# A change to a kernel

A Trainium2 kernel in Tile. Each change is traced through the code before it is run; then its result is given, and at the end why.

## The inputs

From the reference program:

~~~python
D_MODEL = 1024
BATCH = 1
SEQ = 512
DEPTH = 2
GRID_W = 64
CTX_LEN = 256
N_MOD = 9
D_FF = 2816
DEEPNORM_ALPHA = (2.0 * DEPTH) ** 0.25
DEEPNORM_BETA = (8.0 * DEPTH) ** -0.25
LN_EPS = 1e-6
GLA_HEADS = 4
GLA_DK = 32
GLA_DV = 64
GLA_GATE_RANK = 16
GLA_GATE_TAU = 16.0
GLA_CHUNK = 64
GLA_W = GLA_HEADS * GLA_DV
SWA_Q_HEADS = 8
SWA_KV_HEADS = 2
SWA_HEAD_DIM = 64
SWA_WINDOW = 128
SWA_BLOCK = 128
SWA_W = SWA_Q_HEADS * SWA_HEAD_DIM
ROPE_BASE = 10000.0
RWKV_HEADS = 4
RWKV_N = 64
RWKV_DECAY_RANK = 64
RWKV_A_RANK = 64
RWKV_GATE_RANK = 128
RWKV_GN_EPS = 64e-5
RWKV_W = RWKV_HEADS * RWKV_N
RWKV_SIZES = (RWKV_W, RWKV_W, RWKV_W, RWKV_DECAY_RANK, RWKV_DECAY_RANK,
              RWKV_A_RANK, RWKV_A_RANK, RWKV_GATE_RANK)
RWKV_IN = 3 * RWKV_W + 2 * RWKV_DECAY_RANK + 2 * RWKV_A_RANK + RWKV_GATE_RANK
D_IN = (2 * GLA_HEADS * GLA_DK + 2 * GLA_W + 2 * GLA_GATE_RANK
        + SWA_W + 2 * SWA_KV_HEADS * SWA_HEAD_DIM + RWKV_IN)
~~~

The reference program's inputs, by name, type and shape:

~~~text
x: float32 [1, 512, 1024]
c: float32 [1, 1024]
ctx: float32 [1, 256, 1024]
c_ctx: float32 [1024]
w_ada: float32 [2, 1024, 9216]
b_ada: float32 [2, 9216]
ffn1_wg: float32 [2, 1024, 2816]
ffn1_wu: float32 [2, 1024, 2816]
ffn1_wd: float32 [2, 2816, 1024]
ffn2_wg: float32 [2, 1024, 2816]
ffn2_wu: float32 [2, 1024, 2816]
ffn2_wd: float32 [2, 2816, 1024]
ln_g: float32 [2, 3, 1024]
ln_b: float32 [2, 3, 1024]
w_in: float32 [2, 1024, 2720]
w_out: float32 [2, 1024, 1024]
gla_gate_up: float32 [2, 2, 16, 128]
gla_gate_bias: float32 [2, 2, 128]
gla_norm_g: float32 [2, 256]
swa_sink: float32 [2, 8]
rwkv_mu: float32 [2, 1152]
rwkv_w0: float32 [2, 2, 256]
rwkv_w_up: float32 [2, 2, 64, 256]
rwkv_a0: float32 [2, 2, 256]
rwkv_a_up: float32 [2, 2, 64, 256]
rwkv_g_up: float32 [2, 128, 256]
rwkv_k_k: float32 [2, 256]
rwkv_k_a: float32 [2, 256]
rwkv_r_k: float32 [2, 4, 64]
rwkv_gn_g: float32 [2, 256]
rwkv_gn_b: float32 [2, 256]
~~~

## The kernel

This version passes the check below. Parts that the changes do not touch are left out, as marked.

~~~python
import math
from contextlib import ExitStack
import numpy as np
import concourse.bass as bass
import concourse.tile as tile
from concourse import mybir
F32 = mybir.dt.float32
BF16 = mybir.dt.bfloat16
F32R = mybir.dt.float32r
U32 = mybir.dt.uint32
AF = mybir.ActivationFunctionType
ALU = mybir.AluOpType
PSUM = bass.MemoryType.PSUM
DRAM = bass.MemoryType.DRAM
P = 128
D = 1024
KT = D // P
NX = 512
NC = 256
NT = NX + NC
DEPTH = 2
DFF = 2816
FT = DFF // P
GROUPS = (0, 4, 8, 12, 16, 19, 22)
GMAX = 5
NMOD = 9
ALPHA = (2.0 * DEPTH) ** 0.25
LN_EPS = 1e-6
GN_EPS = 64e-5
C0 = math.exp(-0.5)
TAU = 16.0
NEG = -1.0e30
V_BADA = 0
V_LNG = 72
V_LNB = 96
V_GB = 120
V_NG = 122
V_MU = 124
V_W0 = 133
V_A0 = 137
V_KK = 141
V_KA = 143
V_RK = 145
V_GG = 147
V_GNB = 149
V_SINK = 151
NV = 159
T_RW = 0
T_GQ = 9
T_GK = 10
T_GV = 11
T_GG = 13
T_SQ = 15
T_SK = 19
T_SV = 20
class Stream:
    def __init__(self, name, idx, n, side):
        self.name, self.idx, self.n, self.side = name, idx, n, side
        self.nb, self.nch, self.nseg = n // P, n // 32, n // 256
        self.alpha = None
X = Stream("x", 0, NX, "left")
C = Stream("c", 1, NC, "right")
def _consts():
# ... lines 64 to 104 left out
    c["i16"] = np.tile(np.eye(16, dtype=f)[None], (P, 1, 1))
# ... lines 106 to 143 left out
CONSTS = _consts()
class K:
    def __init__(self, ctx, tc, ins, out):
        self.ctx, self.tc, self.nc, self.ins, self.out = ctx, tc, tc.nc, ins, out
    def pool(self, es, name, side=None, bufs=1):
        return es.enter_context(self.tc.tile_pool(name=name, bufs=bufs, side=side))
    def setup(self):
        tc, nc, ctx = self.tc, self.nc, self.ctx
        self.cp = self.pool(ctx, "cp")
        self.wpool = {"m": (self.pool(ctx, "wm"), 2, 2)}
        self.stp = self.pool(ctx, "stp")
        self.open_psum(1, 3, 1)
        self.dp = ctx.enter_context(tc.tile_pool(name="dp", bufs=1, space=DRAM))
        X.up = self.pool(ctx, "upx")
        self.ces = ExitStack()
        C.up = self.pool(self.ces, "upc", "right")
        cc = self.cp.tile([P, KT, 2], F32, name="cc")
        nc.scalar.dma_start(cc, self.ins["cc"])
        self.sc = self.cp.tile([P, KT, 38], F32, name="sc")
        nc.vector.memset(self.sc, 0.0)
# ... lines 164 to 167 left out
        for l in range(DEPTH):
            v = self.cp.tile([P, NV], F32, name=f"vec{l}")
            nc.scalar.dma_start(v, self.ins["vec"][l])
            self.vec.append(v)
            self.ms.append([self.cp.tile([P, KT, 2], F32, name=f"ms{l}_{i}") for i in range(NMOD)])
            d = self.cp.tile([P, 34], F32, name=f"dv{l}")
# ... lines 174 to 179 left out
            nc.vector.tensor_scalar(d[:, 20:22], v[:, V_GB:V_GB + 2], -1.0, None, ALU.mult)
            self.dv.append(d)
        with ExitStack() as es:
            self.load_consts(self.pool(es, "tmp"), ("ones_s",))
            self.ones_r = self.cp.tile([P, P], F32R, name="ones_r")
            self.nc.scalar.activation(self.ones_r, self.c["ones_s"], AF.Copy)
        self.load_consts(self.cp, ("ident", "idp", "ones_m", "b64", "hm", "hs", "hq"))
        self.eps = self.cp.tile([P, 2], F32, name="eps")
        nc.vector.memset(self.eps[:, 0:1], LN_EPS)
        nc.vector.memset(self.eps[:, 1:2], GN_EPS)
        self.nsplit = 0
        self.nada, self.tail, self.pre = 8, None, {}
        self.wnames = []
        self.im1 = {s.name: [self.dp.tile([16, 4160], F32, name=f"im1{s.name}{i}") for i in range(2)] for s in (X, C)}
        self.im2 = {s.name: [self.dp.tile([16, 4160], F32, name=f"im2{s.name}{i}") for i in range(2)] for s in (X, C)}
        self.nbatch = 0
        self.rsd = [self.dp.tile([P, NX], F32, name=f"rsd{l}") for l in range(DEPTH)]
        self.spill = {(s.name, l): self.dp.tile([P, KT, s.n], F32, name=f"spill{s.name}{l}")
                      for s in (X, C) for l in range(DEPTH)}
    def load_consts(self, pool, names):
        for n in names:
            t = pool.tile(list(CONSTS[n].shape), F32, name=f"c_{n}")
            self.nc.scalar.dma_start(t, self.ins[f"c_{n}"])
            self.c[n] = t
    def open_psum(self, ln, mm, mi):
        self.pes = ExitStack()
        self.nbank = {"ln": ln, "mm": mm, "mi": mi}
        self.pm = self.psum_pool(self.pes, f"pm{mm}")
    def psum_pool(self, es, name):
        return es.enter_context(self.tc.tile_pool(name=name, bufs=1, space=PSUM))
    def pln(self, name):
        return self.pm.tile([P, 512], F32, name=name, tag="ln", bufs=self.nbank["ln"])
    def pmm(self, name):
        return self.pm.tile([P, 512], F32, name=name, tag="mm", bufs=self.nbank["mm"])
    def weights(self, es, s, raw, n):
        self.wpool["f"] = (self.pool(es, f"wf{s.name}{len(self.wnames)}", s.side), raw, n)
        self.wnames.append(0)
    def work_pool(self, es, s, name):
        pool = self.pool(es, name, s.side)
        self.load_consts(pool, ("eg",))
        s.eg = self.c["eg"]
        return pool
    def dump(self, name, t, n):
        pass
    def mark(self, name):
        pass
    def ada_chunk(self, l, ch):
# ... lines 227 to 231 left out
        ps = self.ada_ps
        for qt in range(4):
            w = self.wpool["f"][0].tile([P, 2, 256], F32, name=f"wa{l}_{ch}_{qt}", tag="wada", bufs=self.nada)
            nc.sync.dma_start(w, self.ins["ada"][l, ch, qt])
            for x in range(2):
                k = 2 * qt + x
                g = k % 4
                nc.tensor.matmul(ps[32 * g:32 * g + 32, :256], self.sc[:, k, 6 - 2 * cc:38 - 2 * cc], w[:, x, :],
                                 start=cc == 0 and k < 4, stop=cc == 3 and k >= 4)
        if cc < 3:
            return
        r = self.wpool["f"][0].tile([P, 2, 256], F32, name=f"adr{l}_{i}", tag="wada", bufs=self.nada)[:, 0]
        nc.vector.tensor_copy(r, ps[:, :256])
        def tail():
            for j in range(2):
                nc.tensor.matmul(ps[:, 256 + 8 * j:264 + 8 * j], r[:, j * P:(j + 1) * P], self.c["sel"],
                                 start=True, stop=True)
            b = self.vec[l][:, V_BADA + 8 * i:V_BADA + 8 * i + 8].rearrange("p (a j) -> p a j", j=2)
            nc.vector.tensor_tensor(self.ms[l][i].rearrange("p (a j) s -> p a j s", j=2),
                                    ps[:, 256:272].rearrange("p (j a s) -> p a j s", j=2, s=2),
                                    b.unsqueeze(3).to_broadcast([P, 4, 2, 2]), ALU.add)
        self.tail = tail
    def ada_tail(self):
        if self.tail is not None:
            t, self.tail = self.tail, None
            t()
    def ada_some(self, n):
        self.credit += n
        while self.credit >= 1 and self.pending:
            self.credit -= 1
            self.ada_chunk(*self.pending.pop(0))
    def ada_need(self, l, i):
        while any(x[0] < l or (x[0] == l and x[1] // 4 <= i) for x in self.pending):
            self.ada_chunk(*self.pending.pop(0))
        while self.pending and self.pending[0][1] % 4:
            self.ada_chunk(*self.pending.pop(0))
        self.ada_tail()
    def load_split(self, ap, k0, n, name, lane):
        nc = self.nc
        wp, nr, nw = self.wpool[lane]
        raw = wp.tile([P, 4, P], F32, name=f"r_{name}", tag="raw", bufs=nr)
        nc.sync.dma_start(raw[:, :n], ap[:, k0:k0 + n])
        hi = wp.tile([P, 4, P], F32R, name=f"h_{name}", tag="whi", bufs=nw)
        lo = wp.tile([P, 4, P], F32R, name=f"l_{name}", tag="wlo", bufs=nw)
        nc.scalar.activation(hi[:, :n], raw[:, :n], AF.Copy)
        self.nsplit += 1
        e = nc.vector if self.nsplit % 2 else nc.gpsimd
        e.tensor_tensor(lo[:, :n], raw[:, :n], hi[:, :n].bitcast(F32), ALU.subtract)
        return hi, lo
    def step(self, n):
        return 4 if n % 4 == 0 or n > 6 else (n + 1) // 2 if n > 4 else n
    def prefetch(self, ap, n, name, lane):
        step = self.step(n)
        for k0 in range(0, n, step):
            self.pre[name, k0] = self.load_split(ap, k0, min(step, n - k0), f"{name}_{k0}", lane)
    def products(self, outs, mh, ml, n, N, lane="f"):
        step = self.step(n)
        for k0 in range(0, n, step):
            w = min(step, n - k0)
            ws = [self.pre.pop((name, k0), None) or self.load_split(ap, k0, w, f"{name}_{k0}", lane) for _, ap, name in outs]
            for k in range(w):
                kk = k0 + k
                for (ps, _, _), (hi, lo) in zip(outs, ws):
                    for a, (wt, mv) in enumerate(((hi, mh), (lo, mh), (hi, ml))):
                        self.nc.tensor.matmul(ps[:, :N], wt[:, k, :], mv[kk][:, :N],
                                              start=kk == 0 and a == 0, stop=kk == n - 1 and a == 2)
    def product(self, ps, ap, mh, ml, n, N, name, lane="f"):
        nc = self.nc
        step = self.step(n)
        for k0 in range(0, n, step):
            w = min(step, n - k0)
            hi, lo = self.pre.pop((name, k0), None) or self.load_split(ap, k0, w, f"{name}_{k0}", lane)
            for k in range(w):
                for a, (wt, mv) in enumerate(((hi, mh), (hi, ml), (lo, mh))):
                    kk = k0 + k
                    nc.tensor.matmul(ps[:, :N], wt[:, k, :], mv[kk][:, :N],
                                     start=kk == 0 and a == 0, stop=kk == n - 1 and a == 2)
    def split(self, hi, lo, src):
        self.nc.scalar.activation(hi, src, AF.Copy)
        self.nc.gpsimd.tensor_tensor(lo, src, hi.bitcast(F32), ALU.subtract)
    def new_u(self, s, nm):
        s.uh = [s.up.tile([P, s.n], F32R, name=f"uh{s.name}{k}_{nm}", tag=f"uh{k}") for k in range(KT)]
        s.ul = [s.up.tile([P, s.n], F32R, name=f"ul{s.name}{k}_{nm}", tag=f"ul{k}") for k in range(KT)]
    def mod_vectors(self, s, l, i, ln):
        nc = self.nc
        nm = f"{s.name}{l}_{i}"
        sh, sc = self.ms[l][3 * i][:, :, s.idx], self.ms[l][3 * i + 1][:, :, s.idx]
        A = self.cp.tile([P, KT], F32, name=f"A{nm}", tag="mvA", bufs=3)
        B = self.cp.tile([P, KT], F32, name=f"B{nm}", tag="mvB", bufs=3)
# ... lines 321 to 331 left out
    def gate_vector(self, s, l, i):
        g = self.cp.tile([P, KT], F32, name=f"gt{s.name}{l}_{i}", tag="gt", bufs=3)
        self.nc.vector.tensor_scalar(g, self.ms[l][3 * i + 2][:, :, s.idx], 1.0 if i == 1 else 0.5, None, ALU.mult)
        return g
    def modulate(self, s, j, t, A, B, pool):
        nc = self.nc
        uf = pool.tile([P, s.n], F32, name="uf", tag="uf", bufs=2)
        nc.vector.tensor_scalar(uf, t, A[:, j:j + 1], B[:, j:j + 1], ALU.mult, ALU.add)
        self.split(s.uh[j], s.ul[j], uf)
    def ffn(self, s, l, f, pool, r, between=0, pmm=None, beside=False):
        nc = self.nc
        pmm = pmm or self.pmm
        i = 0 if f == 0 else 2
        n = s.n
        gt = None
        if f == 0 and l == 0:
            s.alpha = None
        self.mark(f"ffn{s.name}{l}{f}")
        H = {}
        def hidden(m):
            nm = f"{s.name}{l}{f}_{m}"
            if m == 0:
                pg, pu = pmm("pg" + nm), pmm("pu" + nm)
                self.products([(pg, self.ins["wg"][f, l, m], "g" + nm), (pu, self.ins["wu"][f, l, m], "u" + nm)],
                              s.uh, s.ul, KT, n)
            else:
                pg = pmm("pg" + nm)
                self.product(pg, self.ins["wg"][f, l, m], s.uh, s.ul, KT, n, "g" + nm)
                pu = pmm("pu" + nm)
                self.product(pu, self.ins["wu"][f, l, m], s.uh, s.ul, KT, n, "u" + nm)
            sg = pool.tile([P, n], F32, name="sg" + nm, tag="sg", bufs=2)
            if beside:
                nc.scalar.activation(sg, pg[:, :n], AF.Tanh, scale=0.5)
                nc.vector.scalar_tensor_tensor(sg, sg, 1.0, pg[:, :n], ALU.add, ALU.mult)
                nc.vector.scalar_tensor_tensor(sg, sg, 0.5, pu[:, :n], ALU.mult, ALU.mult)
            else:
                nc.scalar.activation(sg, pg[:, :n], AF.Silu)
                nc.vector.tensor_tensor(sg, sg, pu[:, :n], ALU.mult)
            h = pool.tile([P, n], F32R, name="hh" + nm, tag="hh", bufs=GMAX)
            hlo = pool.tile([P, n], F32R, name="hl" + nm, tag="hl", bufs=GMAX)
            self.split(h, hlo, sg)
            H[m] = h, hlo
            for j in range(2 * m, min(2 * m + 2, KT)):
                if s.alpha is not None:
                    s.alpha(j)
            self.ada_some(between)
        hidden(0)
        for gi, (k0, k1) in enumerate(zip(GROUPS[:-1], GROUPS[1:])):
            for m in range(k0 + 1, min(k1 + 1, FT)):
                hidden(m)
            if gt is None:
                self.ada_need(l, 3 * i + 2)
                gt = self.gate_vector(s, l, i)
            if k1 == FT:
                self.ada_need(l, 0)
            hh, hl = zip(*(H.pop(m) for m in range(k0, k1)))
            for j in range(KT):
                py = pmm(f"py{s.name}{l}{f}_{gi}_{j}")
                self.product(py, self.ins["wd"][f, l, j, :, k0:k1], hh, hl, k1 - k0, n, f"d{s.name}{l}{f}_{gi}_{j}")
                nc.vector.scalar_tensor_tensor(r[j], py[:, :n], gt[:, j:j + 1], r[j], ALU.mult, ALU.add)
                if gi == len(GROUPS) - 3:
# ... lines 393 to 395 left out
    def ln_shift(self, s, j, r, pool):
        nc = self.nc
        n = s.n
        if j == 0:
            s.shift = pool.tile([P, n], F32, name="shift", tag="shift")
            ps = self.pln("shift")
            h = pool.tile([P, n], F32R, name="shr", tag="uf", bufs=2)
            nc.scalar.activation(h, r[0], AF.Copy)
            nc.tensor.matmul(ps[:, :n], self.ones_r, h, start=True, stop=True)
            nc.scalar.activation(s.shift, ps[:, :n], AF.Copy)
        nc.gpsimd.tensor_tensor(r[j], r[j], s.shift, ALU.subtract)
    def ln_stat(self, s, j, r, pool):
        nc = self.nc
        n = s.n
        if j == 0:
            s.acc1 = pool.tile([P, n], F32, name="acc1", tag="sg", bufs=2)
            s.acc2 = pool.tile([P, n], F32, name="acc2", tag="sg", bufs=2)
# ... lines 413 to 415 left out
        s.sq = pool.tile([P, n], F32, name="sq", tag="uf", bufs=2)
# ... lines 417 to 421 left out
        if j == KT - 4:
            t = self.cp.tile([P, 1], F32, name="sqt", tag="sqt")
            nc.scalar.activation(t, s.acc2[:, 0:1], AF.Sqrt)
    def ln_apply(self, s, r, pool):
        nc = self.nc
        n = s.n
        self.mark("ln" + s.name)
        q = n // 4
        sv = self.pln("lnst"), self.pmm("lnsq")
        def stat(a, t, start, stop):
            for g in range(4):
                nc.tensor.matmul(sv[a][32 * g:32 * g + 32, :q], self.c["ones_m"], t[:, g * q:(g + 1) * q],
                                 start=start, stop=stop)
        def spread(ps, t):
            for g in range(4):
                nc.tensor.matmul(ps[:, g * q:(g + 1) * q], s.eg[:, g, :], t, start=True, stop=True)
        stat(0, s.acc1, True, False)
        stat(0, r[KT - 2], False, False)
        stat(1, s.acc2, True, False)
        stat(0, r[KT - 1], False, True)
        stat(1, s.sq, False, True)
        ms = pool.tile([P, 3, q], F32, name="lnms", tag="uf", bufs=2)
        nc.vector.tensor_copy(ms[:, 0], sv[0][:, :q])
        nc.scalar.activation(ms[:, 2], sv[0][:, :q], AF.Square)
        nc.vector.tensor_tensor(ms[:, 1], sv[1][:, :q], ms[:, 2], ALU.subtract)
        nc.scalar.activation(ms[:, 1], ms[:, 1], AF.Sqrt, bias=self.eps[:, 0:1])
        nc.vector.reciprocal(ms[:, 2], ms[:, 1])
        mean, rs = s.shift, pool.tile([P, n], F32, name="lnrs", tag="uf", bufs=2)
        mb = self.pmm("lnm")
        spread(mb, ms[:, 0])
        nc.scalar.activation(mean, mb[:, :n], AF.Copy)
        b = self.pln("lnb")
        spread(b, ms[:, 2])
        nc.scalar.activation(rs, b[:, :n], AF.Copy)
        for j in range(3, KT):
            nc.gpsimd.tensor_tensor(r[j], r[j], mean, ALU.subtract)
        return mean, rs
    def ln_next(self, s, l, i, ln, r, pool, rdst=None):
        nc = self.nc
        self.ada_need(l, 3 * i + 1)
        A, B = self.mod_vectors(s, l, i, ln)
        ll, li = ln
        ag = self.cp.tile([P, 2, KT], F32, name=f"ag{s.name}{l}_{i}", tag="agx" if s is X and i == 1 else "ag", bufs=1 if s is X and i == 1 else 3)
# ... lines 465 to 467 left out
        if i == 1:
            self.prefetch(self.ins["win"][l, 6], KT, f"i{s.name}{l}_6", "m")
        else:
            f = i // 2
            for w, x in (("wg", "g"), ("wu", "u")):
                self.prefetch(self.ins[w][f, l, 0], KT, f"{x}{s.name}{l}{f}_0", "f")
        mean, rs = self.ln_apply(s, r, pool)
        for j in range(KT):
            hi, lo = s.uh[j], s.ul[j]
            if j < 3:
                nc.vector.tensor_tensor(r[j], r[j], mean, ALU.subtract)
            t = pool.tile([P, s.n], F32, name="ut", tag="hh", bufs=GMAX)
            nc.vector.scalar_tensor_tensor(t, r[j], A[:, j:j + 1], rs, ALU.mult, ALU.mult)
            if j in (2, 5):
                nc.scalar.activation(t, t, AF.Identity, bias=B[:, j:j + 1])
                self.split(hi, lo, t)
            else:
                nc.scalar.activation(hi, t, AF.Identity, bias=B[:, j:j + 1])
                last = nc.vector.scalar_tensor_tensor(lo, t, B[:, j:j + 1], hi.bitcast(F32), ALU.add, ALU.subtract)
        def alpha(j):
            nc.vector.scalar_tensor_tensor(r[j], r[j], ag[:, 0, j:j + 1], rs, ALU.mult, ALU.mult)
            nc.scalar.activation(r[j], r[j], AF.Identity, bias=ag[:, 1, j:j + 1])
        if rdst is None:
            s.alpha = alpha
# ... lines 492 to 496 left out
        else:
            with self.tc.issue_after(last.ins):
                for j in range(KT):
                    alpha(j)
                    nc.scalar.dma_start(rdst[:, j, :], r[j])
    def ln_out(self, s, r, pool):
        nc = self.nc
        v = self.vec[DEPTH - 1]
        mean, rs = self.ln_apply(s, r, pool)
        for j in range(KT):
            if j < 3:
                nc.vector.tensor_tensor(r[j], r[j], mean, ALU.subtract)
            nc.vector.scalar_tensor_tensor(r[j], r[j], v[:, V_LNG + 16 + j:V_LNG + 17 + j], rs, ALU.mult, ALU.mult)
            nc.scalar.activation(r[j], r[j], AF.Identity, bias=v[:, V_LNB + 16 + j:V_LNB + 17 + j])
            nc.sync.dma_start(self.out[j * P:(j + 1) * P, :], r[j])
    def pmi(self, name):
        return self.pm.tile([P, 512], F32, name=name, tag="mi", bufs=self.nbank["mi"])
    def inproj(self, s, l, m, bank=None):
        ps = (bank or self.pmi)(f"pi{s.name}{l}_{m}")
        self.product(ps, self.ins["win"][l, m], s.uh, s.ul, KT, s.n, f"i{s.name}{l}_{m}", "m")
        return ps
    def rms(self, sq, n, w, psm, name, eps):
        nc, c = self.nc, self.c
        q = n // 4
        ps = psm("rs" + name)
        st = ps[:, 512:512 + q]
        for g in range(4):
            nc.tensor.matmul(st[32 * g:32 * g + 32, :], c["hm"], sq[:, g * q:(g + 1) * q], start=True, stop=True)
        nc.scalar.activation(w, st, AF.Sqrt, bias=eps)
        nc.vector.reciprocal(w, w)
        nc.vector.tensor_tensor(sq.rearrange("p (g t) -> p g t", g=4), w.unsqueeze(1).to_broadcast([P, 4, q]),
# ... lines 528 to 530 left out
    def rw_feature(self, s, l, m, pool, dst, bank):
        nc = self.nc
        n = s.n
        ps = self.inproj(s, l, m, bank)
        F = pool.tile([P, n + 2], F32, name=f"rwF{l}_{m}", tag="rwF")
        S = pool.tile([P, n], F32, name=f"rwS{l}_{m}", tag="rwS")
        nc.gpsimd.memset(F[:, 0:1], 0.0)
        nc.gpsimd.memset(F[:, n + 1:n + 2], 0.0)
        nc.scalar.activation(F[:, 1:n + 1], ps[:, :n], AF.Copy)
        nc.gpsimd.tensor_tensor(S, F[:, 0:n], F[:, 2:n + 2], ALU.add)
        d = self.dv[l]
        nc.scalar.activation(dst, ps[:, :n], AF.Copy, scale=d[:, 9 + m:10 + m])
        nc.vector.scalar_tensor_tensor(dst, S, d[:, m:m + 1], dst, ALU.mult, ALU.add)
    def rwkv(self, s, l, wy, y, state, lanes=None, psi=None):
        nc, c = self.nc, self.c
        vec = self.vec[l]
        n = s.n
        nm = f"{s.name}{l}"
        self.mark("rwkv" + nm)
        alone = lanes is not None
        with ExitStack() as es:
            if alone:
                fp, lanes = lanes
            else:
                fp = self.pool(es, f"rwf{nm}", s.side)
                sp = self.pool(es, f"rws{nm}", s.side)
                pp = self.psum_pool(es, f"rwp{nm}")
                lanes = [(sp, lambda name: pp.tile([P, 512], F32, name=name, tag="l", bufs=3))] * 2
            self.load_consts(fp, ("rwm", "lvm", "rst64", "i16"))
            wup = fp.tile([P, 256], F32, name="wup")
            aup = fp.tile([P, 256], F32, name="aup")
            gup = fp.tile([P, 256], F32, name="gup")
            nc.sync.dma_start(wup, self.ins["wup"][l])
            nc.sync.dma_start(aup, self.ins["aup"][l])
            nc.sync.dma_start(gup, self.ins["gup"][l])
            T = [{}, {}]
            if l == 0:
                z = lanes[0][0].tile([P, 520], F32, name="zero", tag="GM")
# ... lines 569 to 571 left out
            def feature(name, m, p=None):
                t = fp.tile([P, n], F32, name=f"{name}_{m}", tag=name, bufs=1 if p is None else 2)
                self.rw_feature(s, l, m, lanes[0][0], t, psi)
                for q in ((0, 1) if p is None else (p,)):
                    T[q][name] = t
                return t
            class Lane:
                pass
            def lane(p):
                ln = Lane()
                ln.p, ln.T, ln.y = p, T[p], y[p]
                ln.sp, ln.psm = lanes[p]
                ln.fsp = lanes[0][0]
                ln.w = (wup, aup, gup)
                ln.wy, ln.VU, ln.vts, ln.seen, ln.seenp, ln.state = wy, None, set(), set(), set(), state
                if wy:
                    T[p]["pr"] = fp.tile([P, n], F32, name=f"pr{p}", tag="pr", bufs=2 if alone else 1)
                return ln
            def project(p):
                sp, psm = lanes[0][0], lanes[p][1]
                kx = feature("kx", 2 + p, p)
                k = fp.tile([P, n], F32, name=f"kk{p}", tag="kk", bufs=2)
                sq = sp.tile([P, n], F32, name=f"ksq{p}", tag="rwS")
# ... lines 595 to 600 left out
                nc.vector.scalar_tensor_tensor(k, kx, vec[:, V_KK + p:V_KK + p + 1], k, ALU.mult, ALU.mult)
                T[p]["kk"] = k
                yield
                if wy:
                    feature("rr", p, p)
                    yield
                feature("vv", 4 + p, p)
                yield
            pairs = ((0, 1), (1, 0)) if s is X else ((0, 0),)
            def batch(ln, segs):
                return self.rw_batch(s, l, ln, segs, segs is pairs[-1])
            feature("zw", 6)
            nc.scalar.activation(T[0]["zw"], T[0]["zw"], AF.Tanh)
            feature("za", 7)
            if alone:
                a = lane(0)
                ba = batch(a, pairs[0])
                next(ba)
# ... lines 619 to 621 left out
            def others():
                for _ in project(1):
                    yield
                if wy:
                    feature("zg", 8)
                    nc.scalar.activation(T[0]["zg"], T[0]["zg"], AF.Tanh, scale=0.5)
                    nc.vector.tensor_scalar(T[0]["zg"], T[0]["zg"], 0.5, 0.5, ALU.mult, ALU.add)
                    yield
            def finish(ln):
                if wy:
                    self.mark("  rwout" + nm)
                    self.rw_out(s, l, ln)
                    self.dump(f"{s.name}mix{6 + ln.p}_{l}", ln.y, n)
            if alone:
                for _ in ba:
                    pass
                b = lane(1)
                bb = batch(b, pairs[0])
                next(bb)
# ... lines 641 to 653 left out
            for p in range(2):
                ln = lane(p)
                for segs in pairs:
                    for _ in batch(ln, segs):
                        pass
                    yield
                finish(ln)
    def rw_values(self, ln, nm, seg, dst):
        nc = self.nc
        pv = ln.psm("tv" + nm)
        for a in range(2):
            t0 = seg * 256 + a * P
            nc.tensor.transpose(pv[:, a * P:(a + 1) * P], ln.T["vv"][:, t0:t0 + P], self.c["ident"])
        for d in dst:
            for c2 in range(2):
                hs = slice(64 * c2, 64 * c2 + 64)
                nc.scalar.activation(ln.VU[hs, d, c2::2].rearrange("p a h t -> p a (h t)"),
                                     pv[hs, :256].rearrange("p (a t) -> p a t", a=2), AF.Copy)
    def rw_inverse16(self, s, ln, GM, Xt, new):
# ... lines 673 to 679 left out
        B = GM[:, :, :, :, 1, :].rearrange("p d h a t -> p (d h a) t")
# ... lines 681 to 683 left out
        N, M = sq16(new("sg", [272], 2)), new("sg", [272], 2)
# ... lines 685 to 688 left out
        Y = new("TY", [512])
        T = Y[:, 272:336]
# ... lines 691 to 693 left out
        AX = mybir.AxisListType.X
# ... lines 695 to 713 left out
        O = sq16(new("sg", [272], 2))
# ... lines 715 to 720 left out
    def rw_batch(self, s, l, ln, segs, end):
# ... lines 722 to 724 left out
        wup, aup, _ = ln.w
        nm = f"{s.name}{l}{p}{segs[0]}"
        self.mark("  batch" + nm)
        W = 256
        sl = [slice(g * W, g * W + W) for g in segs]
        pc = slice(p * P, (p + 1) * P)
        H = [slice(0, 64), slice(64, 128)]
        def new(tag, shape, bufs=1):
            return sp.tile([P] + shape, F32, name=f"{tag}{nm}", tag=tag, bufs=bufs)
        r4 = lambda a: a.rearrange("p (c t) -> p c t", c=4)
        ra = lambda a: a.rearrange("p (a c t) -> p a c t", a=2, c=2)
        KB = new("KB", [2, 2, 4, 64])
        kt, bt = KB[:, :, :, 0::3, :], KB[:, :, :, 1:3, :]
        KR = new("KR", [2, 12, 64])
        L = new("L", [2, W])
        er = new("er", [2, 4, 65])
        HB = new("HB", [2, 2, 4, 64])
        rst = c["rst64"].rearrange("p c t -> p (c t)")
        for d in range(2):
            ps = ln.psm(f"wa{d}" + nm)
            nc.tensor.matmul(ps[:, 0:256], wup[H[d], pc], T["zw"][H[d], sl[d]], start=True, stop=True)
            nc.tensor.matmul(ps[:, 256:512], aup[H[d], pc], T["za"][H[d], sl[d]], start=True, stop=True)
            v = 2 * d + p
# ... lines 748 to 755 left out
        DC = []
# ... lines 757 to 770 left out
        VU = [ln.VU[:, i] for i in vi]
# ... lines 772 to 785 left out
                nc.vector.tensor_tensor(kap[:, :, 1 - c2], ra(T["kk"][:, sl[d]])[:, :, c2], ek[:, :, c2], ALU.mult)
# ... lines 787 to 799 left out
        GM = new("GM", [2, 2, 2, 6, 64])
# ... lines 801 to 826 left out
        R = new("KB", [2, 2, 2, 2, 64])
# ... lines 828 to 851 left out
        for lv in range(2):
            ML = new("ML", [512]).rearrange("p (i t) -> p i t", t=64)
            nc.gpsimd.tensor_tensor(ML, GM[:, :, :, :, 1, :].rearrange("p d h a t -> p (d h a) t"),
                                    c["lvm"][:, lv].unsqueeze(1).to_broadcast([P, 8, 64]), ALU.mult)
            TT = new("TY", [512]).rearrange("p (i t) -> p i t", t=64)
# ... lines 857 to 861 left out
            Y = new("TY", [512]).rearrange("p (i t) -> p i t", t=64)
# ... lines 863 to 879 left out
        RP = new("HB", [2, 2, 4, 64])
        PSI = new("L", [2, 4, 64])
# ... lines 882 to 917 left out
        pz = ln.psm("cz" + nm).rearrange("p (n d t) -> p n d t", n=4, d=2)
        py = None
# ... lines 920 to 923 left out
        for n in range(4):
# ... lines 925 to 938 left out
            if not fin:
                if s is C and end and n == 3:
                    zn = self.stp.tile([P, 2, 64], F32, name=f"Z{nm}{n}", tag=f"Zst{p}")
                else:
                    zn = sp.tile([P, 2, 64], F32, name=f"Z{nm}{n}", tag="Z", bufs=2)
# ... lines 944 to 951 left out
    def rw_out(self, s, l, ln):
# ... lines 953 to 955 left out
        sq = ln.fsp.tile([P, n], F32, name=f"rosq{l}{p}", tag="rwS")
        ps = ln.psm("rom")
# ... lines 958 to 975 left out
    def gla(self, s, l, wy, o, state, env, psi=None):
# ... lines 977 to 979 left out
        nm = f"{s.name}{l}"
        self.mark("gla" + nm)
        if True:
# ... lines 983 to 987 left out
            w = wp.tile([P, 4, P], F32, name=f"r_z{nm}", tag="raw", bufs=nr)
# ... lines 989 to 995 left out
            z = ep.tile([P, n], F32, name="glz", tag="glz")
            nc.scalar.activation(z, ps[:, :n], AF.Copy)
            ps = self.inproj(s, l, T_GK, psi)
            kq = ep.tile([P, 2, n], F32, name=f"glkq{nm}", tag="glkq")
# ... lines 1000 to 1005 left out
            def gates(m):
                ps = self.inproj(s, l, T_GG + m, psi)
                g = ep.tile([P, n], F32, name=f"glg{m}", tag=f"glx{m}" if env["early"] is None else f"glg{m}")
                nc.scalar.activation(g, ps[:, :n], AF.Tanh, scale=0.5)
                nc.vector.scalar_tensor_tensor(g, g, 1.0, ps[:, :n], ALU.add, ALU.mult)
                gate.append(g)
# ... lines 1012 to 1020 left out
            full = lambda t, b=1, pool=sp: pool.tile([P, n], F32, name=f"{t}{nm}", tag=t, bufs=b)
            self.load_consts(fp, ("glm", "rst32"))
            gu = fp.tile([P, 256], F32, name="ggu")
            nc.sync.dma_start(gu, self.ins["ggu"][l])
            vtok = fp.tile([P, nb, 256], F32, name="glvt")
            def values(m):
                ps = self.inproj(s, l, T_GV + m, psi)
                v = full("gla_e")
                nc.vector.tensor_copy(v, ps[:, :n])
                pt = psm("glvt")[:, 0:512].rearrange("p (a t) -> p a t", t=P)
                for tb in range(nb):
                    nc.tensor.transpose(pt[:, tb, :], v[:, tb * P:(tb + 1) * P], c["ident"])
                nc.scalar.activation(vtok[:, :, m * P:(m + 1) * P], pt[:, :nb, :], AF.Copy)
# ... lines 1034 to 1038 left out
            cc = fp.tile([P, 2, n], F32, name=f"glc{nm}", tag="glc")
            for d in range(2):
                a, e = full("glKS", 2), full("gla_e")
                x = fp.tile([P, n], F32, name=f"glx{d}", tag=f"glx{d}")
# ... lines 1043 to 1058 left out
            for d in range(2):
# ... lines 1060 to 1062 left out
                if wy:
                    Q = fp.tile([P, n], F32, name=f"glqd{d}")
# ... lines 1065 to 1067 left out
                Dc = sp.tile([P, nch], F32, name=f"glD{d}")
                nc.vector.tensor_copy(Dc, cv(ed)[:, :, end])
                D.append(Dc)
                h = fp.tile([P, n], F32, name=f"glkh{d}")
# ... lines 1072 to 1075 left out
            def double(w):
                for d in range(2):
                    Dv = D[d].rearrange("p (m s) -> p m s", s=2)
                    kv = kh[d].rearrange("p (m s t) -> p m s t", s=2, t=w)
                    bc = [P, n // (2 * w), w]
                    nc.vector.tensor_tensor(kv[:, :, d], kv[:, :, d], Dv[:, :, 1 - d:2 - d].to_broadcast(bc), ALU.mult)
                    if wy:
                        qv = qd[d].rearrange("p (m s t) -> p m s t", s=2, t=w)
                        nc.gpsimd.tensor_tensor(qv[:, :, 1 - d], qv[:, :, 1 - d], Dv[:, :, d:d + 1].to_broadcast(bc), ALU.mult)
                    D2 = sp.tile([P, n // (2 * w)], F32, name=f"glD{d}_{w}")
                    nc.vector.tensor_tensor(D2, Dv[:, :, 0], Dv[:, :, 1], ALU.mult)
                    D[d] = D2
            def states():
                Sall, kt = [], []
                pt = psm("glkt").rearrange("p (d a t) -> p d a t", d=2, t=P)
                for d in range(2):
                    for tb in range(nb):
                        nc.tensor.transpose(pt[:, d, tb, :], kh[d][:, tb * P:(tb + 1) * P], c["ident"])
                    kt.append(sp.tile([P, nb, P], F32, name=f"glkt{d}", tag="glkt", bufs=2))
# ... lines 1095 to 1098 left out
                U = psm("glU").rearrange("p (d a t) -> p d a t", d=2, t=64)
# ... lines 1100 to 1104 left out
                for d in range(2):
                    S = fp.tile([P, nb, 64], F32, name=f"glS{d}")
# ... lines 1107 to 1111 left out
                    for a, b in zip(order, order[1:] + [None]):
                        if b is None:
                            if s is X:
                                break
                            dst = self.stp.tile([P, 64], F32, name=f"glSe{d}_{l}", tag=f"glSe{d}")
# ... lines 1117 to 1129 left out
            Acc = ep.tile([P, 4, nb, 32], F32, name="glA", tag="glz")
# ... lines 1131 to 1149 left out
            for lv in range(5):
                hb = 1 << lv
                v4 = lambda a: a.rearrange("p (m s t) -> p m s t", s=2, t=hb)
                QS = full("glQS", 2)
                sh = [P, n // (2 * hb), hb]
                if lv == 0:
                    nc.gpsimd.tensor_copy(v4(QS)[:, :, 0, :], v4(lg[1])[:, :, 0, :])
                    nc.gpsimd.tensor_copy(v4(QS)[:, :, 1, :], v4(lg[0])[:, :, 1, :])
                    KS = k
                else:
                    KS = full("glKS", 2)
# ... lines 1161 to 1174 left out
            A = [w.tile([P, 2, nb, P], F32, name=f"glB{p}", tag=t) for p, (w, t) in enumerate(((ep, "glkq"), (fp, "glc")))]
# ... lines 1176 to 1229 left out
            for p in range(2):
                w = sp.tile([P, n // 4], F32, name=f"glw{p}", tag="glw")
# ... lines 1232 to 1235 left out
    def swa_tables(self, s, pool):
        if s is X:
            self.load_consts(pool, ("rope", "prm"))
    def swa_in(self, s, l, m, t, pool, psm, psi):
        nc, c = self.nc, self.c
        ps = self.inproj(s, l, m, psi)
        nc.scalar.activation(t, ps[:, :s.n], AF.Copy)
        if s is X and m != T_SV:
# ... lines 1244 to 1248 left out
            w = pool.tile([P, NX], F32, name="ropet", tag="ropet", bufs=1)
# ... lines 1250 to 1254 left out
    def swa(self, s, l, wy, o, state, es, psm, pss, side, kv):
# ... lines 1256 to 1259 left out
        nm = f"{s.name}{l}"
        self.mark("swa" + nm)
        if True:
            fp = self.pool(es, f"swf{nm}", side)
            sp = self.pool(es, f"sws{nm}", side, 2)
            if s is X:
                idb = fp.tile([P, P], BF16, name="idb" + nm)
                nc.vector.tensor_copy(idb, c["ident"])
                swf = sp.tile([P, 2, P], F32, name="swf" + nm, tag="ropet", bufs=1)
                nc.scalar.dma_start(swf, self.ins["c_swm"])
                swm = fp.tile([P, 2, P], BF16, name="swm" + nm)
                nc.vector.tensor_copy(swm, swf)
            def stacked(a, m, name):
                t = fp.tile([P, 2, 2, m], F32R, name=name + nm)
                for g in range(2):
                    src = a[64 * g:64 * g + 64, :m]
                    own, other = slice(64 * g, 64 * g + 64), slice(64 - 64 * g, 128 - 64 * g)
                    for hs in (own, other):
                        nc.scalar.activation(t[hs, g, 0], src, AF.Copy)
                    nc.vector.tensor_tensor(t[own, g, 1], src, t[own, g, 0].bitcast(F32), ALU.subtract)
                    nc.gpsimd.tensor_tensor(t[other, g, 1], src, t[own, g, 0].bitcast(F32), ALU.subtract)
                return t
            k, v = kv
            vtok = (self.stp if s is C else fp).tile([P, nb, P], F32, name=f"swvt{nm}", tag="swvt" + s.name)
# ... lines 1284 to 1292 left out
            KC = stacked(state["k"], NC, "swKC")
            KX = stacked(k, n, "swKX") if s is X else None
            sink8 = fp.tile([P, 8], F32, name="swsk" + nm)
            nc.vector.tensor_scalar(sink8, vec[:, V_SINK:V_SINK + 8], 1.0 / sc, None, ALU.mult)
            def queries(j):
                q = o[j]
                QS = sp.tile([P, 2, n], F32R, name=f"swQS{j}", tag="swQS", bufs=2)
                for g in range(2):
                    own, other = slice(64 * g, 64 * g + 64), slice(64 - 64 * g, 128 - 64 * g)
                    nc.scalar.activation(QS[own, g], q[own], AF.Copy)
                    e = nc.vector if g else nc.gpsimd
                    e.tensor_tensor(QS[other, g], q[own], QS[own, g].bitcast(F32), ALU.subtract)
                return QS
            yield
            nxt = queries(0)
            for j in range(4):
                QS, nxt = nxt, queries(j + 1) if j < 3 else None
                for qb in range(nb):
# ... lines 1311 to 1316 left out
                    PT = sp.tile([P, 2, 5, P], F32, name="swPT", tag="swPT")
                    ws = []
                    for g in range(2):
                        h = j + 4 * g
                        qs = QS[:, g, qb * P:(qb + 1) * P]
                        st = sp.tile([P, 4], F32, name="swst", tag="swst", bufs=4)
                        e = sp.tile([P, 642], F32, name="swSs", tag="swSs", bufs=4)
                        S = pss("swS")
# ... lines 1325 to 1360 left out
    def mix(self, s, l, alone, state):
        wy = s is X or l < DEPTH - 1
        nm = f"{s.name}{l}"
        with ExitStack() as es:
            mo = [None] * KT
            def outs(name, js):
                if not wy:
                    return
                mp = self.pool(es, f"{name}{nm}", s.side)
                for j in js:
                    mo[j] = mp.tile([P, s.n], F32, name=f"mo{j}_{nm}")
            def bank(pool, tag, bufs, w=512):
                return lambda name: pool.tile([P, w], F32, name=name, tag=tag, bufs=bufs)
# ... lines 1374 to 1406 left out
            else:
# ... lines 1408 to 1414 left out
                with ExitStack() as e2:
# ... lines 1416 to 1421 left out
                    k = (self.stp if s is C else wi).tile([P, s.n], F32, name=f"swk{nm}", tag="swk" + s.name)
                    v = wi.tile([P, s.n], F32, name="swv", tag="swv")
# ... lines 1424 to 1438 left out
    def wout(self, s, l, r, pool):
# ... lines 1440 to 1443 left out
        gt = self.gate_vector(s, l, 1)
        if s is X:
            rs = pool.tile([P, n], F32, name="rsb", tag="hl", bufs=GMAX)
# ... lines 1447 to 1458 left out
    def first(self, s, between):
        nc = self.nc
        with ExitStack() as es:
            rp = self.pool(es, f"r{s.name}0", s.side)
            pool = self.work_pool(es, s, f"f{s.name}0")
            r = [rp.tile([P, s.n], F32, name=f"r{s.name}0_{j}") for j in range(KT)]
            self.weights(es, s, 8 if s is C else 4, 3 if s is C else 2)
            self.ada_need(0, 1)
            A, B = self.mod_vectors(s, 0, 0, None)
# ... lines 1468 to 1472 left out
            with ExitStack() as e2:
                pmm = None
                if s is C:
                    pp = self.psum_pool(e2, "mmc")
                    pmm = lambda name: pp.tile([P, 512], F32, name=name, tag="mmc", bufs=2)
                self.ffn(s, 0, 0, pool, r, between, pmm, s is X)
            self.ln_next(s, 0, 1, (0, 0), r, pool, self.spill[s.name, 0])
    def rest(self, s, l, between):
        with ExitStack() as es:
            rp = self.pool(es, f"r{s.name}{l + 1}", s.side)
            pool = self.work_pool(es, s, f"f{s.name}{l + 1}")
            r = [rp.tile([P, s.n], F32, name=f"r{s.name}{l + 1}_{j}") for j in range(KT)]
# ... lines 1485 to 1513 left out
def layout(inputs):
# ... lines 1515 to 1521 left out
    def cols(w):
        L, kk, mm = w.shape
        return w.reshape(L, kk // P, P, mm // P, P).transpose(0, 3, 2, 1, 4)
# ... lines 1525 to 1551 left out
    def put(c0, x):
        n = x.shape[1] // P
        v[:, :, c0:c0 + n] = x.reshape(DEPTH, n, P).transpose(0, 2, 1)
# ... lines 1555 to 1571 left out
    return m
def build(tc, ins, out):
    with ExitStack() as ctx:
        K(ctx, tc, ins, out).run()
def kernel(**inputs):
# ... lines 1577 to 1579 left out
    arrays, ins = {}, {}
    for name, a in layout(inputs).items():
        arrays[f"in_{name}"] = a
        ins[name] = nc.dram_tensor(f"in_{name}", a.shape, mybir.dt.from_np(a.dtype), kind="ExternalInput").ap()
    out = nc.dram_tensor("out_0", (D, NX), F32, kind="ExternalOutput").ap()
# ... lines 1585 to 1589 left out
~~~

## The check

Each version is built for the chip and then run in the instruction-level simulator with its race detector on. The run must end, and the outputs must be finite and agree with the reference within bounds. A version can fail by a data race, a semaphore race, a deadlock, NaN or inf, wrong values, a read of memory that it has not written, or a refusal by the build. The simulator fills memory that was never written with NaN and refuses most reads of bytes that still belong to an earlier tile. Tile gives a tile its slot at its first write; tiles of one tag take their slots in the order in which the code first writes them, while other ready work may be reordered; a deadlock over slots is found when the kernel is built.

## Change 1, to the kernel above

~~~diff
--- before.py
+++ after.py
@@ -286,15 +286,18 @@
             self.pre[name, k0] = self.load_split(ap, k0, min(step, n - k0), f"{name}_{k0}", lane)
     def products(self, outs, mh, ml, n, N, lane="f"):
         step = self.step(n)
-        for k0 in range(0, n, step):
-            w = min(step, n - k0)
-            ws = [self.pre.pop((name, k0), None) or self.load_split(ap, k0, w, f"{name}_{k0}", lane) for _, ap, name in outs]
-            for k in range(w):
-                kk = k0 + k
-                for (ps, _, _), (hi, lo) in zip(outs, ws):
-                    for a, (wt, mv) in enumerate(((hi, mh), (lo, mh), (hi, ml))):
-                        self.nc.tensor.matmul(ps[:, :N], wt[:, k, :], mv[kk][:, :N],
-                                              start=kk == 0 and a == 0, stop=kk == n - 1 and a == 2)
+        ws = {}
+        for k in range(n):
+            if k % step == 0:
+                for _, ap, name in outs:
+                    ws[name, k] = self.pre.pop((name, k), None) or self.load_split(ap, k, min(step, n - k), f"{name}_{k}", lane)
+            for ps, _, name in outs:
+                for i, wt in enumerate(ws[name, k - k % step]):
+                    self.nc.tensor.matmul(ps[:, :N], wt[:, k % step, :], mh[k][:, :N], start=k == 0 and i == 0, stop=False)
+        for k in range(n):
+            for ps, _, name in outs:
+                self.nc.tensor.matmul(ps[:, :N], ws[name, k - k % step][0][:, k % step, :], ml[k][:, :N],
+                                      start=False, stop=k == n - 1)
     def product(self, ps, ap, mh, ml, n, N, name, lane="f"):
         nc = self.nc
         step = self.step(n)
@@ -472,18 +475,16 @@
             for w, x in (("wg", "g"), ("wu", "u")):
                 self.prefetch(self.ins[w][f, l, 0], KT, f"{x}{s.name}{l}{f}_0", "f")
         mean, rs = self.ln_apply(s, r, pool)
+        ts = []
         for j in range(KT):
-            hi, lo = s.uh[j], s.ul[j]
             if j < 3:
                 nc.vector.tensor_tensor(r[j], r[j], mean, ALU.subtract)
-            t = pool.tile([P, s.n], F32, name="ut", tag="hh", bufs=GMAX)
+            t = pool.tile([P, s.n], F32, name="ut", tag="hh" if j < GMAX else "hl", bufs=GMAX)
             nc.vector.scalar_tensor_tensor(t, r[j], A[:, j:j + 1], rs, ALU.mult, ALU.mult)
-            if j in (2, 5):
-                nc.scalar.activation(t, t, AF.Identity, bias=B[:, j:j + 1])
-                self.split(hi, lo, t)
-            else:
-                nc.scalar.activation(hi, t, AF.Identity, bias=B[:, j:j + 1])
-                last = nc.vector.scalar_tensor_tensor(lo, t, B[:, j:j + 1], hi.bitcast(F32), ALU.add, ALU.subtract)
+            nc.scalar.activation(s.uh[j], t, AF.Identity, bias=B[:, j:j + 1])
+            ts.append(t)
+        for j in range(KT):
+            last = nc.vector.scalar_tensor_tensor(s.ul[j], ts[j], B[:, j:j + 1], s.uh[j].bitcast(F32), ALU.add, ALU.subtract)
         def alpha(j):
             nc.vector.scalar_tensor_tensor(r[j], r[j], ag[:, 0, j:j + 1], rs, ALU.mult, ALU.mult)
             nc.scalar.activation(r[j], r[j], AF.Identity, bias=ag[:, 1, j:j + 1])
@@ -528,10 +529,11 @@
                                 c["hq"].unsqueeze(2).to_broadcast([P, 4, q]), ALU.mult)
         nc.tensor.matmul(ps[:, :n], c["hs"], sq, start=True, stop=True)
         return ps[:, :n]
-    def rw_feature(self, s, l, m, pool, dst, bank):
+    def rw_feature(self, s, l, m, pool, dst, bank, ps=None):
         nc = self.nc
         n = s.n
-        ps = self.inproj(s, l, m, bank)
+        if ps is None:
+            ps = self.inproj(s, l, m, bank)
         F = pool.tile([P, n + 2], F32, name=f"rwF{l}_{m}", tag="rwF")
         S = pool.tile([P, n], F32, name=f"rwS{l}_{m}", tag="rwS")
         nc.gpsimd.memset(F[:, 0:1], 0.0)
@@ -569,9 +571,9 @@
                 nc.gpsimd.memset(z, 0.0)
                 for x in self.im2[s.name]:
                     nc.sync.dma_start(x.rearrange("a b -> (a b)").rearrange("(p e) -> p e", e=520), z)
-            def feature(name, m, p=None):
+            def feature(name, m, p=None, ps=None):
                 t = fp.tile([P, n], F32, name=f"{name}_{m}", tag=name, bufs=1 if p is None else 2)
-                self.rw_feature(s, l, m, lanes[0][0], t, psi)
+                self.rw_feature(s, l, m, lanes[0][0], t, psi, ps)
                 for q in ((0, 1) if p is None else (p,)):
                     T[q][name] = t
                 return t
@@ -609,7 +611,12 @@
             pairs = ((0, 1), (1, 0)) if s is X else ((0, 0),)
             def batch(ln, segs):
                 return self.rw_batch(s, l, ln, segs, segs is pairs[-1])
-            feature("zw", 6)
+            pz = [None]
+            if s is X:
+                pz = [(b or self.pmi)(f"pi{nm}_{m}") for b, m in ((psi, 6),)]
+                self.products([(ps, self.ins["win"][l, m], f"i{nm}_{m}") for ps, m in zip(pz, (6,))],
+                              s.uh, s.ul, KT, n, "m")
+            feature("zw", 6, ps=pz[0])
             nc.scalar.activation(T[0]["zw"], T[0]["zw"], AF.Tanh)
             feature("za", 7)
             if alone:
~~~

### Trace

1. The hunks, in order.
 - `products`: it now fills a dict `ws` with (hi, lo) pairs. The first pass multiplies hi and lo by `mh` for all k, and a second pass multiplies hi by `ml`. It touches tags `raw`, `whi`, `wlo`, the banks in `outs`, and the start and stop flags.
 - `ln_next`: it keeps eight `ut` tiles in `ts`, j = 0..4 in tag `hh` and j = 5..7 in tag `hl`. All `uh` writes come first, then all `ul` writes on VectorE. The `split` path for j = 2 and 5 is gone.
 - `rw_feature`: it takes an optional bank `ps`.
 - `feature`: it passes `ps` through.
 - `rwkv`: for X, feature 6 is computed by `products` in lane "m" with one output.

2. Flags in `products`. With n = KT = 8, `step(8)` returns 4. The first matmul of each bank is k = 0, i = 0 with `start=True`. The middle one (k = 3, i = 1) has start False and stop False. The last is second-pass k = 7 with `stop=True`. Each output has its own bank, `pg` or `pu`. The Trainium skill's PSUM page says that the clear covers the whole bank on the quadrants written, and no second start falls in either bank. The 24 terms per bank are the same hi·mh, lo·mh and hi·ml as before, so the sum is right.

3. Indices. For k = 5, `k - k % step` is 4 and `wt[:, 1, :]` is read, which holds contraction tile 5. The key `(name, 4)` was stored at k = 4. `self.pre.pop((name, k), None)` at k = 0 and 4 matches the keys of `prefetch`, since `range(0, 8, 4)` gives the same numbers. In the old form each chunk's pair had its last read inside its own chunk. Now the hi tile of chunk 0 is read again in the second pass. Does the pool have slots for that?

4. Slot counts. `load_split` unpacks `wp, nr, nw = self.wpool[lane]` and allocates `whi` and `wlo` with `bufs=nw`. `weights` stores `(pool, raw, n)`. In `first` the call is `self.weights(es, s, 8 if s is C else 4, 3 if s is C else 2)`, so X gets raw 4 and nw 2, while C gets raw 8 and nw 3. `hidden(0)` in `ffn` calls `products` with two outputs in lane "f".

5. Old trace for X, nw = 2. Chunk 0 loads g_0 and u_0 into the two `whi` slots. All 24 of its matmuls run, and both tiles are done. Chunk 4 loads g_4 and u_4 into the same slots. It fits exactly.

6. New trace for X in `first`.
 - k = 0: g_0 takes `whi` slot 0 and u_0 takes slot 1. `wlo` is filled in the same way.
 - k = 0..3, first pass: eight matmuls per bank read the four tiles. The two lo tiles are then finished.
 - k = 4: `load_split` for g_4 has its activation write `whi`. Both slots are held, because g_0 hi is still to be read by `ws[name, k - k % step][0]` for k = 0..3 in the second pass, and so is u_0 hi.
 - g_0 can be freed only after the second-pass matmul on `pg` with k = 3.

7. Can the scheduler lift those second-pass matmuls over the blocked ones? They write `ps[:, :N]`, the same bytes of `pg` that first-pass k = 4..7 write earlier in the code. Tile tracks write-after-write through each tile's access history, so second-pass k = 0 on `pg` follows first-pass k = 7 on `pg`. That one reads g_4 hi. The circle is: g_4's slot waits for g_0's or u_0's release; g_0's release waits for `pg` k = 7; `pg` k = 7 waits for g_4. The other slot is no help, for u_0's release waits for `pu` k = 7, which needs u_4, and u_4 is first written after g_4 in the same tag. No reordering opens this circle.

8. Could a prefetch in the unprinted part of `first` change the count? Those lines are left out. A prefetch adds no slots: four hi tiles are needed by the two outputs, two per bank even at best, and g_0, g_4, u_0, u_4 in that order with two slots would already have stuck the old chunk 0. The printed `weights` call fixes nw before `ffn`, and `ffn` calls `products` with the default lane.

9. C in `first`, nw = 3: g_0, u_0, g_4 fill the slots. `pg` can run both passes on g_0 and g_4 while `pu` waits, since they are different tiles. If the scheduler lifts `pg`'s second pass, g_0 is freed and u_4 gets its slot. So C may get through by reordering, or may stick if that order is not taken. The slot counts of `rest` are in omitted lines, so nothing is claimed there.

10. Lane "m" for feature 6: `self.wpool = {"m": (..., 2, 2)}` and one output. The chunks i_0 and i_4 need two hi tiles and two lo tiles, just the slots available. The names agree: `prefetch` uses `f"i{s.name}{l}_6"` and the new call uses `f"i{nm}_{m}"` with nm = `x{l}`. `"m"` lands in the `lane` parameter. The bank comes from `psi` or `self.pmi`, as `inproj` took it, and all its uses in `rw_feature` follow. This call holds.

11. `ln_next`: eight live `ut` tiles need five `hh` and three `hl` slots, and both tags have `bufs=GMAX` = 5. Sizes are [P, s.n] at four bytes in F32 and F32R alike. `ts[j]` is written by the VectorE multiply before the `uh` activation and the final `ul` operation read it. For j = 2 and 5, hi = round(t + B) and lo = (t + B) − hi, the form the other six j already use. `last` is bound on the final trip, before `issue_after(last.ins)`. All operands lie in SBUF, legal for VectorE and ScalarE. Closed.

12. Weighing. The arithmetic, banks, names and the `ln_next` tags come out sound. The fault met first is the slot cycle on `whi` in X's first FFN: four hi tiles must outlive the first pass, each bank needs two of them at once, and the pool has two slots, already taken by one of each output. It holds under every schedule and should appear when the kernel is built. The forecast is a deadlock over slots.

Verdict before the run: it deadlocks (chance of passing: 4 in 100).

### Result

The version deadlocked.

~~~text
DeadlockException: Deadlock detected!
Tile agx1_1_28201 (needed by I-28202, InstTensorScalarPtr from kernel.py::468) is waiting for a slot of tag 'agx' of pool 'cp' (bufs=1); all of that tag's slots are held by agx0_1_9565.
Tile h_gx00_0_4_6338 (needed by I-6340, InstActivation from kernel.py::276) is waiting for a slot of tag 'whi' of pool 'wfx1' (bufs=2); all of that tag's slots are held by h_gx00_0_0_6310, h_ux00_0_0_6316.
Tile r_ux00_1_0_6443 (needed by I-6444, InstDMACopy from kernel.py::273) is waiting for a slot of tag 'raw' of pool 'wfx1' (bufs=4); all of that tag's slots are held by r_gx00_0_4_6336, r_gx00_1_0_6406, r_gx00_1_4_6424, r_ux00_0_4_6342.
Tile agx0_2_22431 (needed by I-22432, InstTensorScalarPtr from kernel.py::468) is waiting for a slot of tag 'ag' of pool 'cp' (bufs=3); all of that tag's slots are held by agc0_2_14425, agc1_0_17660, agc1_1_20545.
Tile gtc1_0_18186 (needed by I-18187, InstTensorScalarPtr from kernel.py::337) is waiting for a slot of tag 'gt' of pool 'cp' (bufs=3); all of that tag's slots are held by gtc0_1_14060, gtc0_2_15091, gtx0_0_6856.
Tile wa1_12_3_9335 (needed by I-9336, InstDMACopy from kernel.py::235) is waiting for a slot of tag 'wada' of pool 'wfx1' (bufs=3); all of that tag's slots are held by wa1_12_0_9323, wa1_12_1_9327, wa1_12_2_9331.
Tile h_ix0_7_0_9760 (needed by I-9762, InstActivation from kernel.py::276) is waiting for a slot of tag 'whi' of pool 'wm' (bufs=2); all of that tag's slots are held by h_ix0_6_0_9586, h_ix0_6_4_9592.
Tile r_ix0_2_0_9804 (needed by I-9805, InstDMACopy from kernel.py::273) is waiting for a slot of tag 'raw' of pool 'wm' (bufs=2); all of that tag's slots are held by r_ix0_7_0_9758, r_ix0_7_4_9776.
Tile h_oc0_1_4_14147 (needed by I-14149, InstActivation from kernel.py::276) is waiting for a slot of tag 'whi' of pool 'wfc2' (bufs=3); all of that tag's slots are held by h_oc0_0_0_14087, h_oc0_0_4_14105, h_oc0_1_0_14129.
[cut]
~~~

## Trying a fix

Steps 6 and 7 found this fault. Tile h_gx00_0_4_6338 waits for a `whi` slot of pool wfx1 (bufs=2), held by h_gx00_0_0_6310 and h_ux00_0_0_6316. The `agx`, `raw`, `wada` and wm entries likely queue behind it; the message is cut.

~~~diff
--- before.py
+++ after.py
@@ -287,15 +287,13 @@
     def products(self, outs, mh, ml, n, N, lane="f"):
         step = self.step(n)
-        ws = {}
-        for k in range(n):
-            if k % step == 0:
-                for _, ap, name in outs:
-                    ws[name, k] = self.pre.pop((name, k), None) or self.load_split(ap, k, min(step, n - k), f"{name}_{k}", lane)
-            for ps, _, name in outs:
-                for i, wt in enumerate(ws[name, k - k % step]):
+        for ps, ap, name in outs:
+            ws = {}
+            for k in range(n):
+                if k % step == 0:
+                    ws[k] = self.pre.pop((name, k), None) or self.load_split(ap, k, min(step, n - k), f"{name}_{k}", lane)
+                for i, wt in enumerate(ws[k - k % step]):
                     self.nc.tensor.matmul(ps[:, :N], wt[:, k % step, :], mh[k][:, :N], start=k == 0 and i == 0, stop=False)
-        for k in range(n):
-            for ps, _, name in outs:
-                self.nc.tensor.matmul(ps[:, :N], ws[name, k - k % step][0][:, k % step, :], ml[k][:, :N],
+            for k in range(n):
+                self.nc.tensor.matmul(ps[:, :N], ws[k - k % step][0][:, k % step, :], ml[k][:, :N],
                                       start=False, stop=k == n - 1)
     def product(self, ps, ap, mh, ml, n, N, name, lane="f"):
~~~

Each output now finishes both passes before the next loads, so two hi tiles are live and two slots suffice. The order g_0, g_4, u_0, u_4 is also that of the prefetches in `ln_next`; u_0 waits only for `pg` matmuls. No space is added, and each bank keeps its 24 terms and one start. The remaining risk is a second slot cycle in left-out lines, or one through the eight `ut` tiles in `hh` and `hl`. Chance of passing: 83 in 100.

The patched version passed the check.

The run confirms that the cycle is gone and no other fault stops the check; the patched version was not run on a chip. The patch cures the fault. Its code no longer places `pu`'s `mh` pass ahead of `pg`'s `ml` pass, even where slots suffice; the banks differ, so the scheduler may still reorder them there. "before the next loads" is false: `ln_next` prefetches both outputs. "u_0 waits only for `pg` matmuls" is false: the subtraction into `lo` also reads g_0's hi tile.

## Why change 1 failed

The deciding rule is that a slot stays held until its tile's last reader has run; it comes from the code and the build's message. Tiles of one tag are first written in code order, and the message shows that order in X's first FFN: g_0 and u_0 hold the slots while g_4 waits. With u_0 written ahead of g_4, three hi slots are the least that the failing form can use, even if `pg` runs both its passes ahead of `pu`. In the passing kernel, all three products of a chunk were done inside that chunk, so two slots sufficed.

On a chip. The build stops while the instructions are being ordered, so no program exists and nothing reaches a chip.

The trace in hindsight. Steps 6 and 7 decided it: the hi tiles kept for the second pass, against two slots, with the write order on `pg` and `pu` closing the circle.

One side claim, in step 8, does not hold: the order g_0, g_4, u_0, u_4 with two slots need not have stuck the old chunk 0. In the old form `pg`'s chunk-0 matmuls need no u tile, so by the reordering that step 9 allows they can run first and free g_0's slot for u_0. Step 8 is also wrong that a prefetch could not have mattered: with g_0 and g_4 written first, `pg` could run both its passes and free both slots for u_0 and u_4, even in the failing form. The forecast therefore rested on there being no such prefetch in the left-out lines of `first`; the message, in which u_0 holds a slot and g_4 waits, bears that out. Step 12's count of four is that of the code order; with `pg` ahead, as in step 9, three are enough.

The message confirms the counts of step 4 for X (`whi` bufs=2, `raw` bufs=4 in `wfx1`). Step 9's doubt about C with three slots is likely settled: the shown part has C waiting in `wfc2`, likely past its first FFN. The patched version passed with the one-output call of step 10 and the `ln_next` change of step 11 in place, though neither was tested alone.

To carry over. When a loop over weight chunks is split into two passes and the second rereads the first pass's tiles, follow the tag's first writes in order, prefetches included, and ask at each one which earlier tiles can already be released under the `bufs` that each caller gives. One output may finish both passes ahead of another, but accumulation into the same bank keeps its second pass behind its first. Outputs times chunks is enough slots if no other tile of the tag is held meanwhile, but not always the least.
